# A change to a kernel

A Trainium2 kernel in Tile. Each change is traced through the code before it is run; then its result is given, and at the end why.

## The inputs

From the reference program:

~~~python
D_MODEL = 1024
BATCH = 1
SEQ = 1024
DEPTH = 1
DEC_BATCH = 8
DEC_SEQ = 4
PAST_LEN = 256
PAGE_SIZE = 128
DA_DK = 64
DA_DV = 2 * DA_DK
DA_HEADS = D_MODEL // DA_DV
DA_QK_W = 2 * DA_HEADS * DA_DK
DA_V_W = DA_HEADS * DA_DV
RET_HEADS = 4
RET_DK = D_MODEL // RET_HEADS
RET_DV = D_MODEL // RET_HEADS
RET_QK_W = RET_HEADS * RET_DK
RET_V_W = RET_HEADS * RET_DV
RET_CHUNK = 128
RET_THETA = 10000.0
IN_WIDTHS = (DA_QK_W, DA_QK_W, DA_V_W, RET_QK_W, RET_QK_W, RET_V_W, RET_V_W, D_MODEL, D_MODEL)
W_IN_COLS = sum(IN_WIDTHS)
Q_BLOCK = 128
D_FF = 2816
HALF_STEP = 0.5
ROPE_THETA = 10000.0
NORM_EPS = 1e-6
SUBLN_EPS = 1e-5
GN_EPS = 1e-5
N_MOD = 9
NEG_INF = -1e30
kernel_name = 'hybrid_diffattn_retention_macaron_step'
~~~

The reference program's inputs, by name, type and shape:

~~~text
x_prompt: float32 [1, 1024, 1024]
x_sample: float32 [8, 4, 1024]
cache_k: float32 [1, 20, 128, 16, 64]
cache_v: float32 [1, 20, 128, 8, 128]
state_ret: float32 [1, 8, 4, 256, 256]
page_table: int32 [8, 2]
c_prompt: float32 [1, 1024]
c_sample: float32 [8, 1024]
ada_w: float32 [1, 1024, 9216]
ada_b: float32 [1, 9216]
norm_ffn1: float32 [1, 1024]
norm_mix: float32 [1, 1024]
norm_ffn2: float32 [1, 1024]
ffn1_w_in: float32 [1, 1024, 5632]
ffn1_w_out: float32 [1, 2816, 1024]
ffn2_w_in: float32 [1, 1024, 5632]
ffn2_w_out: float32 [1, 2816, 1024]
w_in: float32 [1, 1024, 9216]
w_out: float32 [1, 1024, 1024]
lam_q1: float32 [1, 64]
lam_k1: float32 [1, 64]
lam_q2: float32 [1, 64]
lam_k2: float32 [1, 64]
subln_g: float32 [1, 128]
ret_norm_g: float32 [1, 1024]
norm_final: float32 [1024]
~~~

## The kernel

This version passes the check below. Parts that the changes do not touch are left out, as marked.

~~~python
import math
from contextlib import ExitStack
from itertools import chain, islice
import numpy as np
import concourse.bass as bass
import concourse.tile as tile
from concourse import mybir
from concourse.masks import make_identity
F32 = mybir.dt.float32
F32R = mybir.dt.float32r
I32 = mybir.dt.int32
AF = mybir.ActivationFunctionType
ALU = mybir.AluOpType
AX = mybir.AxisListType
PSUM = bass.MemoryType.PSUM
DRAM = bass.MemoryType.DRAM
P = 128
HR, QR = 528, 264
D = 1024
KT = 8
SEQ = 1024
NB, TS = 8, 4
NS = NB * TS
ROWS = SEQ + NS
RB = 352
NRB = 3
AHEAD = 5
SC = RB - NS
DFF = 2816
CHUNKS = [[0, 1], [2, 3, 4, 5], [6, 7, 8, 9], [10, 11, 12, 13], [14, 15, 16, 17], [18, 19, 20, 21]]
CHUNKS2 = [[0, 1], [2, 3, 4, 5], [6, 7, 8, 9], [10, 11, 12, 13], [14, 15, 16, 17], [18, 19], [20, 21]]
PAST = 256
LAM_INIT = 0.8 - 0.6 * math.exp(-0.3 * 0)
RH = 4
C_DK, C_EPS6, C_EPS5, C_N0, C_TRI, C_MASK, C_N = 0, 32, 33, 34, 34, 418, 546
S_MSK, S_SELD, S_CV, S_DKS, S_MC, S_SUM, S_BCM, S_DQ, S_N = 0, 64, 96, 98, 102, 110, 142, 174, 302
def _tables():
    f = np.float32
    pos = np.concatenate([np.arange(SEQ), PAST + np.tile(np.arange(TS), NB)]).astype(f)
# ... lines 40 to 42 left out
    cosd = np.tile(np.cos(ang), (4, 1)).astype(f)
# ... lines 44 to 79 left out
    tt = np.tile(np.arange(TS, dtype=np.float64), NB)
# ... lines 81 to 84 left out
    sm[:64, S_SUM:S_SUM + 32] = np.tile(np.eye(32, dtype=f), (2, 1))
# ... lines 86 to 91 left out
def build(tc, i):
    nc = tc.nc
    V, S, T, G = nc.vector, nc.scalar, nc.tensor, nc.gpsimd
# ... lines 95 to 97 left out
    def pool(stack, name, bufs=1, **kw):
        if kw.get("space") is not DRAM:
            kw["reuse_waits"] = "tile"
        return stack.enter_context(tc.tile_pool(name=name, bufs=bufs, **kw))
    def f(ap):
        return ap.bitcast(F32)
# ... lines 104 to 108 left out
    def psum(mm, aux, big, stay=False):
        if banks[0]:
            banks[0][0].close()
        if not stay:
            if bigs[0]:
                bigs[0][0].close()
            es = ExitStack()
            bigs[0] = (es, pool(es, "psb", space=PSUM), big)
        es = ExitStack()
        banks[0] = (es, pool(es, "ps", space=PSUM), mm, aux)
    psum(3, 3, 1)
    def mm_ps(name):
        return banks[0][1].tile([P, 512], F32, tag="mm", name=name, bufs=banks[0][2])
    def aux_ps(name):
        return banks[0][1].tile([P, 512], F32, tag="aux", name=name, bufs=banks[0][3])
    def big_ps(name):
        return bigs[0][1].tile([P, 1024], F32, tag="big", name=name, bufs=bigs[0][2])
    xd = dr.tile([KT * P, ROWS], F32, name="xd")
    gd = [dr.tile([P, ROWS], F32, name=f"gd{k}") for k in range(DFF // P)]
    od = [dr.tile([P, SEQ], F32, name=f"od{k}") for k in range(KT)]
    rd = [dr.tile([P, SEQ], F32, name=f"rd{k}") for k in range(KT)]
    ud = [dr.tile([P, SEQ], F32, name=f"ud{k}") for k in range(KT)]
    md = [dr.tile([2 * P, SEQ], F32, name=f"md{k}") for k in range(KT // 2)]
    ident = cp.tile([P, P], F32, name="ident")
    make_identity(nc, ident)
    ones = cp.tile([P, P], F32, name="ones")
    V.memset(ones[:], 1.0)
    cm = cp.tile([P, C_N0], F32, name="cm")
# ... lines 137 to 139 left out
    pgt = cp.tile([1, 16], I32, name="pgt")
    ld(out=pgt[:], in_=i["page_table"].rearrange("b n -> (b n)").unsqueeze(0))
    idx = []
    def page_index():
        n = len(idx)
        idx.append(nc.sync.value_load(pgt[0:1, n:n + 1], min_val=0, max_val=i["cache_k"].shape[1] - 1))
    hh = [act.tile([P, ROWS], F32R, name=f"hh{k}") for k in range(KT)]
    hl = [act.tile([P, ROWS], F32R, name=f"hl{k}") for k in range(KT)]
    def acth(out, in_, scale=1.0):
        if isinstance(scale, float):
            S.activation(out, in_, AF.Copy, scale=scale)
        else:
            S.activation(out, in_, AF.Identity, scale=scale)
    def split(h, l, src, scale=1.0, eng=None):
        acth(h, src, scale)
        if eng is G:
            for a in range(0, h.shape[1], 2):
                G.tensor_tensor(out=l[:, a:a + 2, :], in0=src[:, a:a + 2, :], in1=f(h)[:, a:a + 2, :], op=ALU.subtract)
        elif isinstance(scale, float) and scale == 1.0:
            (eng or V).tensor_tensor(out=l, in0=src, in1=f(h), op=ALU.subtract)
        else:
            V.scalar_tensor_tensor(out=l, in0=src, scalar=scale, in1=f(h), op0=ALU.mult, op1=ALU.subtract)
    def rbs(rb):
        return slice(rb * RB, (rb + 1) * RB)
    class W:
        def __init__(self, stack, raw, parts, eng=None, **kw):
            self.name = f"w{W.n}"
            W.n += 1
            self.p = pool(stack, self.name, **kw)
            self.raw, self.parts, self.eng = raw, parts, eng
        def load(self, src, k, c, name):
            raw = self.p.tile([P, k, c], F32, tag="wr", name=name + "r", bufs=self.raw)
            ld(out=raw[:], in_=src.rearrange("(k p) c -> p k c", p=P))
            return raw
        def out(self, k, c, name):
            return (self.p.tile([P, k, c], F32R, tag="wh", name=name + "h", bufs=self.parts),
                    self.p.tile([P, k, c], F32R, tag="wl", name=name + "l", bufs=self.parts))
        def get(self, src, k, c, name):
            raw = self.load(src, k, c, name)
            h, l = self.out(k, c, name)
            split(h[:], l[:], raw[:], eng=self.eng)
            return h, l
        def pair(self, src, name, interleaved):
            raws = [self.load(src[kh * 512:(kh + 1) * 512, :], 4, 256, f"{name}{kh}") for kh in range(2)]
            a = self.out(8, P, name + "a")
            b = self.out(8, P, name + "b")
            for kh, raw in enumerate(raws):
                ks = slice(kh * 4, kh * 4 + 4)
                for j, (h, l) in enumerate((a, b)):
                    v = raw[:, :, j::2] if interleaved else raw[:, :, j * P:(j + 1) * P]
                    split(h[:, ks, :], l[:, ks, :], v, eng=self.eng)
            return a, b
    W.n = 0
    behind = [None]
    def mm3(out, ws, xs, first=True, last=True, **kw):
        n = len(ws)
        for j, ((wh, wl_), (xh, xl)) in enumerate(zip(ws, xs)):
            T.matmul(out, wh, xh, start=first and j == 0, stop=False, **kw)
            T.matmul(out, wh, xl, start=False, stop=False, **kw)
            behind[0] = T.matmul(out, wl_, xh, start=False, stop=last and j == n - 1, **kw).ins
    def unit_g(w, rb, name):
        p_ = mm_ps(name)
        h, l = w
        for a in (0, 4):
            mm3(p_[:, :RB], [(h[:, k, :], l[:, k, :]) for k in range(a, a + 4)],
                [(hh[k][:, rbs(rb)], hl[k][:, rbs(rb)]) for k in range(a, a + 4)], first=a == 0, last=a == 4)
            if a == 0:
                yield
        return p_
    def unit(w, rb, name):
        return run(unit_g(w, rb, name))
    def step(side):
        at = behind[0]
        if at is None:
            return next(side, None)
        with tc.issue_after(at):
            next(side, None)
        behind[0] = at
    def weave(main, side, ratio):
        due = 0.0
        for _ in main:
            due += ratio
            while due >= 1.0:
                due -= 1.0
                step(side)
        for _ in side:
            pass
    def zeros(t):
        m, n = t.shape
        V.tensor_scalar(out=t[:], in0=ones[:m, 0:1].to_broadcast([m, n]), scalar1=0.0, scalar2=None, op0=ALU.mult)
    vT = cp.tile([P, 113], F32, name="vT")
    cs = cp.tile([P, KT, 18], F32R, name="cs")
    csf = cp.tile([P, KT, 9], F32, name="csf")
    with tc.tile_pool(name="init", bufs=1) as ip:
        vec = ip.tile([P, P], F32, name="vec")
# ... lines 235 to 243 left out
        c9 = ip.tile([9, D], F32, name="c9")
# ... lines 245 to 252 left out
    subg = cp.tile([P, 1], F32, name="subg")
    V.tensor_scalar(out=subg[:], in0=vT[:, 112:113], scalar1=(1.0 - LAM_INIT) * 0.5, scalar2=None, op0=ALU.mult)
    retg = cp.tile([P, KT], F32, name="retg")
    V.tensor_scalar(out=retg[:], in0=gret, scalar1=0.25, scalar2=None, op0=ALU.mult)
    nlam = cp.tile([P, 1], F32, name="nlam")
    with tc.tile_pool(name="lam", bufs=1) as lp:
        lv = lp.tile([P, 4, 64], F32, name="lv")
        for j, n in enumerate(("lam_q1", "lam_k1", "lam_q2", "lam_k2")):
            ld(out=lv[:, j, :], in_=i[n][0].partition_broadcast(P))
        pr = lp.tile([P, 2, 64], F32, name="pr")
        for j in range(2):
            V.tensor_tensor(out=pr[:, j, :], in0=lv[:, 2 * j, :], in1=lv[:, 2 * j + 1, :], op=ALU.mult)
        sm_ = lp.tile([P, 2], F32, name="sm_")
        V.tensor_reduce(out=sm_[:], in_=pr[:], op=ALU.add, axis=AX.X)
        le = lp.tile([P, 2], F32, name="le")
# ... lines 268 to 270 left out
    RY = 3
    rsq = pool(root, "rsq")
    def rsqrt_cols(sums, scale, eps, name):
        m, n = sums.shape
        x, h, a, y = (rsq.tile([P, 8], F32, tag=f"r{c}", name=f"r{c}{name}", bufs=2)[:m, :n] for c in "xhay")
# ... lines 276 to 283 left out
        for _ in range(3):
# ... lines 285 to 296 left out
    def rsqrt_s(src, n, scale, eps, name):
        p_ = aux_ps(f"rs{name}")
        for j, a in enumerate(src):
            T.matmul(p_[:, :n], ones[:], a, start=j == 0, stop=j == len(src) - 1)
        r = rsq.tile([P, RB], F32, tag="rr", name=f"rr{name}")
        S.activation(r[:, :n], p_[:, :n], AF.Sqrt, bias=eps, scale=scale)
        V.reciprocal(out=r[:, :n], in_=r[:, :n])
        return r
    def run(g):
        while True:
            try:
                next(g)
            except StopIteration as e:
                return e.value
    mods = {}
    def quarter(o):
        return ident[:].rearrange("p (q x) -> p q x", x=32)[:, :, o:o + 9]
    def ada(w, vectors):
        todo = [(v, u, kq) for v in vectors for u in range(2) for kq in range(4)]
        def load(n):
            (j, _, _, whole), u, kq = todo[n]
            c0 = j * D + u * 512
            return (w.load if whole else w.get)(i["ada_w"][0][kq * 256:(kq + 1) * 256, c0:c0 + 512], 2, 512, f"ada{j}_{u}_{kq}")
        def finish(pa, j, kind, g, whole, u):
            pt, t = pa[:, 512:], mods[j]
            T.matmul(pt[:, :36], ab[:], quarter(0) if whole else pick[:], start=True, stop=True)
            tv = t[:, 4 * u:4 * u + 4, :]
            b = vT[:, j * 8 + 4 * u:j * 8 + 4 * u + 4].unsqueeze(2).to_broadcast([P, 4, 9])
            V.tensor_tensor(out=tv, in0=pt[:, :36].rearrange("p (k v) -> p k v", v=9), in1=b, op=ALU.add)
            if kind == "scale":
                V.scalar_tensor_tensor(out=tv, in0=tv, scalar=1.0,
                                       in1=g[:, 4 * u:4 * u + 4].unsqueeze(2).to_broadcast([P, 4, 9]),
                                       op0=ALU.add, op1=ALU.mult)
            elif kind == "half":
                V.tensor_scalar(out=tv, in0=tv, scalar1=0.5, scalar2=None, op0=ALU.mult)
        nxt, ready = load(0), None
        yield
        for n, ((j, kind, g, whole), u, kq) in enumerate(todo):
# ... lines 335 to 337 left out
            if kq == 0:
                m = 9 if whole else 18
                if u == 0:
                    mods[j] = (xp if j < 5 else cp).tile([P, KT, 9], F32, name=f"mod{j}")
# ... lines 342 to 354 left out
    def bc(m, k):
        return m[:, k, 1:9].unsqueeze(2).to_broadcast([P, NB, TS])
    def sumsq(tp, x, rb, acc):
        for k in range(KT):
            if k < 2:
                S.activation(acc[k], x[k][:, rbs(rb)], AF.Square)
            else:
                sq = tp.tile([P, RB], F32, tag="sq", name=f"sq{rb}_{k}", bufs=2)
                S.activation(sq[:], x[k][:, rbs(rb)], AF.Square)
                (V if k % 2 else G).tensor_tensor(out=acc[k % 2], in0=acc[k % 2], in1=sq[:], op=ALU.add)
    def norm(tp, X, rb, mods, gs, sh, tt=None):
        acc = [tp.tile([P, RB], F32, tag=f"acc{j}", name=f"acc{j}_{rb}") for j in range(2)]
# ... lines 367 to 372 left out
        if n < RB:
            dsh = tp.tile([P, KT, 9], F32, tag="dsh", name=f"dsh{rb}")
            V.tensor_tensor(out=dsh[:], in0=sh[:], in1=sh[:, :, 0:1].to_broadcast([P, KT, 9]), op=ALU.subtract)
            xs = tp.tile([P, KT, NS], F32, tag="nxs", name=f"nxs{rb}")
# ... lines 377 to 379 left out
        for k in range(KT):
            t = (tt or tp).tile([P, RB], F32, tag="t", name=f"nt{rb}_{k}", bufs=4)
# ... lines 382 to 392 left out
    def acth_b(out, in_, bias):
        S.activation(out, in_, AF.Identity, bias=bias)
    def residual(tp, x, k, rb, p_, gt):
        residual_at(tp, x, k, rb * RB, RB, p_, gt)
    def residual_at(tp, x, k, c0, wd, p_, gt):
        n = min(wd, SEQ - c0)
        V.scalar_tensor_tensor(out=x[k][:, c0:c0 + n], in0=p_[:, :n], scalar=gt[:, k, 0:1], in1=x[k][:, c0:c0 + n],
                               op0=ALU.mult, op1=ALU.add)
        if n < wd:
            t = tp.tile([P, NS], F32, tag="rs", name=f"rs{k}", bufs=2)
            xs = x[k][:, SEQ:]
            V.tensor_tensor(out=t[:].rearrange("p (b t) -> p b t", t=TS),
                            in0=p_[:, n:wd].rearrange("p (b t) -> p b t", t=TS), in1=bc(gt, k), op=ALU.mult)
            V.tensor_tensor(out=xs, in0=xs, in1=t[:], op=ALU.add)
    def ffn_plain(w, tp, win, fts, lead, pre, back=iter(()), more=iter(()), quiet=0):
        ws = {}
        for q, rb in [(q, rb) for q0 in range(0, len(fts), lead) for rb in range(NRB)
# ... lines 410 to 418 left out
            s_ = tp.tile([P, RB], F32, tag="t", name=f"silu{ft}_{rb}", bufs=4)
# ... lines 420 to 425 left out
    def half(k, c):
        return tuple(t[k][:, c * HR:(c + 1) * HR] for t in (hh, hl))
    def quarters(stack, **kw):
        p_ = pool(stack, "gx", **kw)
        return [[tuple(p_.tile([P, HR], F32R, name=f"g{n}{c}{k}") for n in "hl") for k in range(4)] for c in range(3)]
    def sums(ta, gx):
        def less(a, b, tag, name):
            t = ta.tile([P, HR], F32, tag=tag, name=name, bufs=2)
            u = ta.tile([P, HR], F32, tag="p5", name=name + "u")
            V.tensor_tensor(out=t[:], in0=f(a[0]), in1=f(b[0]), op=ALU.subtract)
            V.tensor_tensor(out=u[:], in0=f(a[1]), in1=f(b[1]), op=ALU.subtract)
            V.tensor_tensor(out=t[:], in0=t[:], in1=u[:], op=ALU.add)
            return t
# ... lines 439 to 449 left out
    def last_sum(ta, gx):
        for k in range(4):
            b21, t2 = half(4 + k, 0), gx[1][k]
            t = ta.tile([P, HR], F32, tag="u2", name=f"t4_{k}", bufs=2)
            u = ta.tile([P, HR], F32, tag="p5", name=f"t4_{k}u")
            V.tensor_tensor(out=t[:], in0=f(b21[0]), in1=f(t2[0][:]), op=ALU.subtract)
            V.tensor_tensor(out=u[:], in0=f(b21[1]), in1=f(t2[1][:]), op=ALU.subtract)
            V.tensor_tensor(out=t[:], in0=t[:], in1=u[:], op=ALU.add)
            split(*half(k, 1), t[:])
            yield
    def ffn_seven(w, ta, gx, win, fts, once, more=iter(()), per=0):
# ... lines 461 to 463 left out
        X_, Q_, Y_ = range(3)
# ... lines 465 to 467 left out
        def weights(ft):
# ... lines 469 to 471 left out
            def two(src, name):
                t = w.p.tile([P, 8, P], F32R, tag=("wh", "wl")[n_slot[0] % 2], name=f"{name}{ft}", bufs=w.parts)
                n_slot[0] += 1
                split(t[:, 0:4, :], t[:, 4:8, :], src)
                return t[:, 0:4, :], t[:, 4:8, :]
            def s_(in0, in1, op, name):
                t = ta.tile([P, 4, P], F32, tag="s", name=f"{name}{ft}", bufs=3)
                V.tensor_tensor(out=t[:], in0=in0, in1=in1, op=op)
                return t[:]
# ... lines 481 to 492 left out
        for ft in fts:
            p = [[banks[0][1].tile([P, 512], F32, tag=f"s{n}{s}", name=f"{n}{ft}_{s}", bufs=1) for s in range(2)]
                 for n in "xqy"]
            p1, u2 = (ta.tile([P, HR], F32, tag=n, name=f"{n}_{ft}", bufs=2) for n in ("p1", "u2"))
            p5, sa = (ta.tile([P, HR], F32, tag=n, name=f"{n}_{ft}") for n in ("p5", "sa"))
# ... lines 498 to 535 left out
    def ffn_out(w, tp, x, wout, gt, after, chunks, reload, bridge=iter(()), more=iter(())):
        def parts(t, ci, q):
            return t[(4 if ci % 2 == 0 else 0) + q]
        def stage(ci):
            for q, ft in enumerate(chunks[ci]):
                if ci == 0:
                    for c in range(2):
                        r = w.p.tile([P, 8, P], F32, tag="wr", name=f"gr{ft}{c}", bufs=w.raw)[:].rearrange("p k c -> p (k c)")[:, :HR]
                        ld(out=r, in_=gd[ft][:, c * HR:(c + 1) * HR])
                        split(*half(4 + 2 * q + c, 0), r)
                else:
                    r = tp.tile([P, ROWS], F32, tag="gr", name=f"gr{ft}", bufs=2)
                    ld(out=r[:], in_=gd[ft][:, :])
                    split(parts(hh, ci, q)[:], parts(hl, ci, q)[:], r[:])
                yield
        assert len(chunks[0]) == 2
        run(stage(0))
        for ci, fs in enumerate(chunks):
# ... lines 554 to 557 left out
            def one(wt, o, rb):
                p_ = aux_ps(f"po{ci}_{o}_{rb}")
                cc = (o * P) % cw
                ws = [(wt[0][:, q, cc:cc + P], wt[1][:, q, cc:cc + P]) for q in range(nf)]
                if ci == 0:
                    c, s = divmod(rb, 2)
                    mm3(p_[:, :QR], ws, [tuple(t[4 + 2 * q + c][:, s * QR:(s + 1) * QR] for t in (hh, hl)) for q in range(nf)])
                    residual_at(tp, x, o, rb * QR, QR, p_, gt())
                else:
                    mm3(p_[:, :RB], ws, [tuple(parts(t, ci, q)[:, rbs(rb)] for t in (hh, hl)) for q in range(nf)])
                    residual(tp, x, o, rb, p_, gt())
            if ci < len(chunks) - 1:
                for ct in range(nf):
                    step(more)
                    wt = w.get(rows[:, ct * cw:(ct + 1) * cw], nf, cw, f"wo{ci}_{ct}")
                    if ci == 0 and ct == 0:
                        reload()
                    for o in range(ct * cw // P, (ct + 1) * cw // P):
# ... lines 576 to 580 left out
            else:
                wts = [w.get(rows[:, ct * cw:(ct + 1) * cw], nf, cw, f"wo{ci}_{ct}") for ct in range(nf)]
                todo = iter(())
                for rb in range(NRB):
                    for o in range(KT):
                        one(wts[o * P // cw], o, rb)
                        if rb == NRB - 1 and o == BO:
                            step(bridge)
                        if o == 2:
# ... lines 590 to 611 left out
    LEAD = 2
    NG = (3, 5, 7)
    NN = 1
    MB = 2
    MC = (6, 7, 8, 9)
    WE = V
    XL = (1, 10)
    XK = 4
    RN = 26
    RU = 0.72
    RD = 1.5
    PQ = 0
    BO = 4
    BE = V
    lower = ExitStack()
    w = W(lower, 2, 4)
    bridge = []
    with ExitStack() as sc, ExitStack() as sb_:
        xp = pool(sc, "x1", side="right")
        ab = xp.tile([P, P], F32, name="ab")
        V.memset(ab[:], 0.0)
        pick = xp.tile([P, 4, 9], F32, name="pick")
        V.tensor_tensor(out=pick[:], in0=quarter(0), in1=quarter(9), op=ALU.add)
        xs1, tas, gx = ExitStack(), ExitStack(), []
        X = pool(xs1, "xa", side="right").tile([P, KT, ROWS], F32, name="X")
        tn = pool(xs1, "n1", side="right")
        tp = pool(sc, "t1")
        with ExitStack() as s2:
            xq = pool(s2, "xn")
            w0 = W(s2, 4, 2)
            for rt in range(9):
                n = P if rt < 8 else NS
                xn = xq.tile([P, D], F32, tag="xn", name=f"xn{rt}", bufs=3)
# ... lines 645 to 656 left out
            run(todo)
        w2 = W(sc, 1, 1)
        more = ada(w2, [(2, "half", None, False), (4, "scale", gmix, False), (3, "shift", None, False), (5, "gate", None, False),
                        (7, "scale", gff2, False), (6, "shift", None, False), (8, "half", None, False)])
        def keep1(X, rb, eng):
            eng(out=xd[:, rbs(rb)].rearrange("(k p) c -> p k c", p=P), in_=X[:, :, rbs(rb)])
        def entry():
            yield from norm(tn, X, 2, mods, 1, 0, tp)
            for rb in range(NRB):
                keep1(X, rb, st)
            xs1.close()
            gx.extend(quarters(tas, side="right"))
            gx.append(pool(tas, "ta", side="right"))
        def back():
            while not gx:
                yield
            yield from sums(gx[3], gx)
        def rv_pair(r):
            return w.pair(win[:, 5120 + r * 256:5120 + (r + 1) * 256], f"rv{r}", False)
        def to_ret():
            yield
            w.eng = BE
            bridge.append(rv_pair(0))
        win1 = i["ffn1_w_in"][0]
        todo = back()
        ffn_plain(w, tp, win1, [0, 1, 2], LEAD, {(0, 0): norm(tn, X, 1, mods, 1, 0, tp), (PQ, 1): entry()}, todo, more, LEAD)
        for _ in todo:
            pass
        psum(0, 0, 1, True)
        ffn_seven(w, gx[3], gx, win1, list(range(3, DFF // P)), last_sum(gx[3], gx), more, 2)
        tas.close()
        psum(3, 3, 1, True)
        X1 = pool(sb_, "xb", side="right").tile([P, KT, ROWS], F32, name="X1")
        x = [X1[:, k, :] for k in range(KT)]
        def reload():
            for k in range(KT):
                ld(out=x[k], in_=xd[k * P:(k + 1) * P, :])
        def after1(tp, rb):
            yield from norm(tp, X1, rb, mods, 4, 3)
            keep1(X1, rb, st if rb == 2 else ld)
        ffn_out(w, pool(sb_, "t1b", side="right"), x, i["ffn1_w_out"][0], lambda: mods[2], after1, CHUNKS, reload, to_ret(), more)
        for _ in more:
            pass
    late = ExitStack()
    sp = pool(late, "samp", side="right")
    gbs, ors = (sp.tile([P, KT, NS], F32, name=n) for n in ("gbs", "ors"))
    rets, rxs = ExitStack(), ExitStack()
    with ExitStack() as left:
        w.eng = G
        up = pool(left, "retu")
        srp = pool(rets, "rets", side="right")
        rp = pool(rets, "ret", side="right")
        rx = pool(rxs, "retx", side="right")
        cosr = up.tile([P, ROWS], F32, name="cosr")
        sinr = up.tile([P, ROWS], F32, name="sinr")
        ld(out=cosr[:], in_=i["t_rot"][2])
        ld(out=sinr[:], in_=i["t_rot"][3])
        tri = up.tile([P, 384], F32, name="tri")
        ld(out=tri[:], in_=i["t_main"][:, C_TRI:C_TRI + 384])
        rq, rk, rv = (rx.tile([P, 2, ROWS], F32, name=n) for n in ("rq", "rk", "rv"))
        def c2(n, o, w_):
            return cs2[:n, o - S_DKS:o - S_DKS + w_]
        def sample_tiles():
            cs2 = srp.tile([P, S_N - S_DKS], F32, name="cs2")
            ld(out=cs2[:], in_=i["t_samp"][:, S_DKS:])
            QX = [srp.tile([P, 544], F32R, name=f"qx{u}") for u in range(2)]
            P96 = srp.tile([96, 64], F32R, name="P96")
            for q in QX + [P96]:
                zeros(q)
            return cs2, QX, P96
        def rope_pair(ws, r, rb, name):
            pe = yield from unit_g(ws[0], rb, f"{name}e{rb}")
            yield
            po = yield from unit_g(ws[1], rb, f"{name}o{rb}")
            c, s_ = cosr[:, rbs(rb)], sinr[:, rbs(rb)]
            for j, (p0, p1, op) in enumerate(((pe, po, ALU.subtract), (po, pe, ALU.add))):
                t = up.tile([P, RB], F32, tag="rt", name=f"{name}t{rb}{j}", bufs=2)
                o = r[:, j, rbs(rb)]
                V.tensor_tensor(out=t[:], in0=p1[:, :RB], in1=s_, op=ALU.mult)
                V.tensor_tensor(out=o, in0=p0[:, :RB], in1=c, op=ALU.mult)
                V.tensor_tensor(out=o, in0=o, in1=t[:], op=op)
            yield
        def values(ws, r, rb):
            for j, ww in enumerate(ws):
                p_ = yield from unit_g(ww, rb, f"rv{r}{j}{rb}")
                S.activation(rv[:, j, rbs(rb)], p_[:, :RB], AF.Copy)
                yield
# ... lines 744 to 761 left out
        def ret_gates(r):
            va, vb = w.pair(win[:, 6144 + r * 256:6144 + (r + 1) * 256], f"rg{r}", False)
            for j, ww in enumerate((va, vb)):
                k = 2 * r + j
                for rb in range(NRB):
                    n = SC if rb == NRB - 1 else RB
                    p_ = yield from unit_g(ww, rb, f"rg{r}{j}{rb}")
                    t = up.tile([P, RB], F32, tag="rt", name=f"rgt{r}{j}{rb}", bufs=2)
# ... lines 770 to 775 left out
        def ret_stream(r):
            so = rp.tile([P, 2, 256], F32, tag="so", name=f"so{r}")
            prev = None
            for c in range(4):
                cs_ = slice(c * 256, (c + 1) * 256)
                def rt(tag, shape, dt=F32, bufs=1):
                    return rp.tile(shape, dt, tag=tag, name=f"{tag}{r}_{c}", bufs=bufs)
# ... lines 783 to 801 left out
                psc = aux_ps(f"psc{r}{c}")
                for j, (o0, q0) in enumerate(((0, 0), (256, P))):
                    n = 256 - q0
                    js = slice(j * P, (j + 1) * P)
# ... lines 806 to 813 left out
                U = big_ps(f"U{r}{c}")
# ... lines 815 to 846 left out
        def ret_sample(r):
            def t_(name, shape, dt=F32, bufs=1):
                return srp.tile(shape, dt, tag="s" + name, name=f"s{name}{r}", bufs=bufs)
            nat = []
            for src, n in ((rk, "k"), (rv, "v")):
# ... lines 852 to 857 left out
                else:
                    V.tensor_copy(out=dst[:], in_=pt[:NS, :256])
                nat.append(dst)
            kf, vf = nat
            K96, V96 = t_("K96", [96, 256], F32R), t_("V96", [96, 256], F32R)
# ... lines 863 to 890 left out
            for b in range(NB):
                sr = srp.tile([P, 2, 256], F32, tag="sst", name=f"st{r}{b}", bufs=4)
                ld(out=sr[:], in_=i["state_ret"][0, b, r].rearrange("(p i) v -> p i v", i=2))
                sh_ = srp.tile([P, 2, 256], F32R, tag="ssth", name=f"sth{r}{b}", bufs=1)
                sl_ = srp.tile([P, 2, 256], F32R, tag="sstl", name=f"stl{r}{b}", bufs=1)
                split(sh_[:], sl_[:], sr[:], G4[r])
                km = srp.tile([96, 256], F32R, tag="skm", name=f"km{r}{b}", bufs=1)
# ... lines 898 to 905 left out
                X_ = aux_ps(f"srx{r}{b}")
                for q in range(2):
                    for j, s_ in enumerate((sh_, sl_)):
                        T.matmul(X_[:64, :256], QX[q][:, b * 64:(b + 1) * 64], s_[:, q, :],
                                 start=q == 0 and j == 0, stop=b > 0 and q == 1 and j == 1)
                if b == 0:
                    T.matmul(X_[:64, :256], P96[:], V96[:], start=False, stop=True)
# ... lines 913 to 924 left out
        for r in range(RH):
# ... lines 926 to 931 left out
            side = chain(stream, sample)
    rxs.close()
    lower.close()
    KP = 3
    KVO = 3
    DST = 52
    DA_PS = (2, 2, 2)
    RATIO = 5
    def da_sample(q_):
        def t_(name, shape, dt=F32, bufs=1, tag=None):
            return q_.tile(shape, dt, tag=tag or name, name=name, bufs=bufs)
# ... lines 943 to 955 left out
        AS = [(t_(f"ash{u}", [P, 544], F32R), t_(f"asl{u}", [P, 544], F32R)) for u in range(2)]
# ... lines 957 to 962 left out
        O = big_ps("so")
        yield
        def front(g, B, vraw, vn):
# ... lines 966 to 968 left out
            if B == 0:
                for u in range(2):
                    split(KTb[u][0][:, :, 256:], KTb[u][1][:, :, 256:], ks[:, hs, :])
                vn.append((t_(f"vnh{g}", [NS, 256], F32R, tag="vnh"), t_(f"vnl{g}", [NS, 256], F32R, tag="vnl")))
                pt = aux_ps(f"vn{g}")
                for h in range(2):
# ... lines 975 to 983 left out
            for j in range(4):
# ... lines 985 to 989 left out
                for r_, cache in ((kr_, i["cache_k"]), (vr_, i["cache_v"])):
                    for pg in range(2):
                        ld(out=r_[:, pg, :], in_=cache[0][bass.ds(idx[2 * b + pg], 1)].rearrange("o s c d -> s (o c d)")[:, hc])
                vraw.append(vr_)
                pt = aux_ps(f"kpt{nm}")
                for h in range(2):
# ... lines 996 to 1011 left out
            V.tensor_tensor(out=co[:], in0=co[:], in1=cvec[:], op=ALU.mult)
            dm = t_(f"sdm{g}{B}", [P, 32], bufs=2, tag="sdm")
            V.tensor_scalar(out=dm[:], in0=cs2[:, S_SELD:S_SELD + 32], scalar1=co[:], scalar2=None, op0=ALU.mult)
            yield
            pa = aux_ps(f"spa{g}{B}")
            for pg in range(2):
                T.matmul(pa[:, pg * 32:(pg + 1) * 32], pe[:, pg * P:(pg + 1) * P], dm[:], start=True, stop=True)
            T.matmul(pa[:NS, 64:96], pe[:, 256:288], dm[:], start=True, stop=True)
            def slots(t, pg):
                return t[:, :528].rearrange("p (j x) -> p j x", x=132)[:, :, pg * 64 + B * 16:]
# ... lines 1022 to 1030 left out
        def back(g, B, vraw, vn):
            a = AS[B]
            Og = O[:64, g * 256:(g + 1) * 256]
            for j in range(4):
# ... lines 1035 to 1038 left out
                mm3(Og, [(a[0][:, j * P + pg * 64:j * P + pg * 64 + 64], a[1][:, j * P + pg * 64:j * P + pg * 64 + 64]) for pg in range(2)],
                    [(vh[:, pg, :], vl[:, pg, :]) for pg in range(2)], first=B == 0 and j == 0, last=False)
                yield
            if B == 0:
# ... lines 1043 to 1079 left out
        rr = rsqrt_s([sq[:].rearrange("p a b -> p (a b)")], 256, 1.0 / P, eps5, "so")[:, :256]
        V.scalar_tensor_tensor(out=qs[:].rearrange("p a b -> p (a b)"), in0=oas[:].rearrange("p a b -> p (a b)"),
                               scalar=subg[:], in1=rr, op0=ALU.mult, op1=ALU.mult)
    with ExitStack() as left, ExitStack() as right:
        gp = pool(left, "gates")
        w = W(left, 2, 2, G)
        up = pool(left, "dau")
        cosd = up.tile([P, ROWS], F32, name="cosd")
        sind = up.tile([P, ROWS], F32, name="sind")
        ld(out=cosd[:], in_=i["t_rot"][0])
        ld(out=sind[:], in_=i["t_rot"][1])
        mask = up.tile([P, P], F32, name="mask")
        ld(out=mask[:], in_=i["t_main"][:, C_MASK:C_MASK + P])
        rq, rk, rv = (up.tile([P, ROWS], F32, name=n) for n in ("daq", "dak", "dav"))
        def rope_half(r, c0, name):
            ww = w.get(win[:, c0:c0 + P], 8, P, name)
            for rb in range(NRB):
                p_ = yield from unit_g(ww, rb, f"{name}p{rb}")
                xs = up.tile([P, RB], F32, tag="xs", name=f"{name}x{rb}", bufs=2)
# ... lines 1099 to 1101 left out
                t = up.tile([P, RB], F32, tag="xt", name=f"{name}t{rb}", bufs=1)
# ... lines 1103 to 1108 left out
        def qkv(h):
            page_index()
            page_index()
            yield from rope_half(rk, 1024 + h * P, f"k{h}")
            yield from rope_half(rq, h * P, f"q{h}")
            ww = w.get(win[:, 2048 + h * P:2048 + (h + 1) * P], 8, P, f"v{h}")
            for rb in range(NRB):
                p_ = yield from unit_g(ww, rb, f"v{h}p{rb}")
                S.activation(rv[:, rbs(rb)], p_[:, :RB], AF.Copy)
                yield
        ends = {}
        def attention(h):
            hc = slice(h * P, (h + 1) * P)
            st0 = dp.tile([P, SEQ], F32R, tag="st0", name=f"st0_{h}")
            st1 = dp.tile([P, SEQ], F32R, tag="st1", name=f"st1_{h}")
            kk0 = dp.tile([P, SEQ], F32R, tag="kk0", name=f"kk0_{h}")
            kk1 = dp.tile([P, SEQ], F32R, tag="kk1", name=f"kk1_{h}")
            kl0 = dp.tile([P, SEQ], F32R, tag="kl0", name=f"kl0_{h}")
            kl1 = dp.tile([P, SEQ], F32R, tag="kl1", name=f"kl1_{h}")
# ... lines 1128 to 1139 left out
            vh = dp.tile([P, 8, P], F32R, tag="vh", name=f"vh_{h}")
            vl = dp.tile([P, 8, P], F32R, tag="vl", name=f"vl_{h}")
            for hf in range(2):
# ... lines 1143 to 1146 left out
                ko = dp.tile([P, 4, P], F32, tag="kvo", name=f"ko{h}{hf}", bufs=KVO)
# ... lines 1148 to 1153 left out
                vo = dp.tile([P, 4, P], F32, tag="kvo", name=f"vo{h}{hf}", bufs=KVO)
# ... lines 1155 to 1159 left out
            def scores(sb, A):
                for qb in (2 * sb, 2 * sb + 1):
                    wd = (qb + 1) * P
                    qc = slice(qb * P, (qb + 1) * P)
                    rs = dp.tile([P, 2], F32, tag="rs", name=f"rs{h}_{qb}", bufs=3)
                    pr = []
                    for c, (s_, k_, l_) in enumerate(((st0, kk0, kl0), (st1, kk1, kl1))):
# ... lines 1167 to 1172 left out
                        mx = dp.tile([P, 1], F32, tag="mx", name=f"mx{h}_{qb}{c}", bufs=3)
                        V.tensor_reduce(out=mx[:], in_=ss[:, :wd], op=ALU.max, axis=AX.X, negate=True)
                        pt = dp.tile([P, SEQ], F32, tag="P", name=f"P{h}_{qb}{c}", bufs=4)
                        S.activation(pt[:, :wd], ss[:, :wd], AF.Exp, bias=mx[:], accum_out=rs[:, c:c + 1])
                        pr.append(pt)
                        if c == 0:
                            yield
# ... lines 1180 to 1185 left out
                    V.scalar_tensor_tensor(out=pr[0][:, :wd], in0=pr[1][:, :wd], scalar=rs[:, 1:2],
                                           in1=pr[0][:, :wd], op0=ALU.mult, op1=ALU.add)
                    A.append(pr[0])
                    yield
            def values(sb, A):
                po = aux_ps(f"o{h}_{sb}")
                parts_ = []
                for kp in range(sb + 1):
# ... lines 1194 to 1200 left out
                    ah = dp.tile([P, 512], F32R, tag="ah", name=f"ah{h}_{sb}{kp}", bufs=2)
                    al = dp.tile([P, 512], F32R, tag="al", name=f"al{h}_{sb}{kp}", bufs=2)
# ... lines 1203 to 1209 left out
                sq = dp.tile([P, 256], F32, tag="osq", name=f"osq{h}_{sb}")
# ... lines 1211 to 1231 left out
            A = [[] for _ in range(4)]
            l2 = dp.tile([P, 8], F32, tag="l2", name=f"l2_{h}", bufs=2)
            on = dp.tile([P, SEQ], F32, tag="on", name=f"on{h}")
            for sb in range(5):
                two = [scores(sb, A[sb])] if sb < 4 else []
                if sb == 0 and h:
                    two.append(ends[h - 1])
                if sb:
                    two.append(values(sb - 1, A[sb - 1]))
                while two:
                    for g in list(two):
# ... lines 1243 to 1251 left out
        def gates(h):
            M = gp.tile([P, SEQ], F32, tag="M", name=f"M{h}")
            ws = {}
            for g, rb in ([(g, rb) for g in (1, 0) for rb in range(NRB)] if h < 7 else
                          [(g, rb) for rb in range(NRB) for g in (1, 0)]):
                if g not in ws:
                    c0 = (7168, 8192)[g] + h * P
                    ws[g] = w.get(win[:, c0:c0 + P], 8, P, f"g{h}_{g}")
                n = SC if rb == NRB - 1 else RB
                r0 = rb * RB
                rc = slice(r0, r0 + n)
                p_ = yield from unit_g(ws[g], rb, f"gp{h}_{g}{rb}")
                t = gp.tile([P, RB], F32, tag="gt", name=f"gt{h}_{g}{rb}", bufs=2)
                S.activation(t[:], p_[:, :RB], AF.Tanh, scale=0.5)
                ov = gp.tile([P, RB], F32, tag="gv", name=f"gv{h}_{g}{rb}", bufs=2)
                if g == 0:
                    for _ in ends[h]:
                        pass
                (st if h == 7 else ld)(out=ov[:, :n], in_=(od, rd)[g][h][:, rc])
                if g == 0:
                    V.scalar_tensor_tensor(out=ov[:, :n], in0=t[:, :n], scalar=1.0, in1=ov[:, :n], op0=ALU.add, op1=ALU.mult)
                    G.tensor_tensor(out=M[:, rc], in0=M[:, rc], in1=ov[:, :n], op=ALU.add)
                    st(out=md[h // 2][h % 2 * P:(h % 2 + 1) * P, rc], in_=M[:, rc])
                    if n < RB:
                        V.tensor_scalar(out=gas[:, h, :], in0=t[:, n:], scalar1=1.0, scalar2=None, op0=ALU.add)
                else:
                    uv = gp.tile([P, RB], F32, tag="gu", name=f"gu{h}_{g}{rb}", bufs=2)
                    (st if h == 7 else ld)(out=uv[:, :n], in_=ud[h][:, rc])
                    G.tensor_tensor(out=ov[:, :n], in0=ov[:, :n], in1=uv[:, :n], op=ALU.mult)
                    V.scalar_tensor_tensor(out=M[:, rc], in0=t[:, :n], scalar=1.0, in1=ov[:, :n], op0=ALU.add, op1=ALU.mult)
                    if n < RB:
                        V.scalar_tensor_tensor(out=gbs[:, h, :], in0=t[:, n:], scalar=1.0, in1=gbs[:, h, :],
                                               op0=ALU.add, op1=ALU.mult)
                yield
        weave(qkv(0), side, RD)
        rets.close()
        sp = pool(late, "samp2", side="right")
        qs, ks, vs, gas = (sp.tile([P, KT, NS], F32, name=n) for n in ("qs", "ks", "vs", "gas"))
# ... lines 1290 to 1292 left out
        for h in range(8):
# ... lines 1294 to 1297 left out
            if h < 7:
                main.append(qkv(h + 1))
            weave(chain(*main), side, DST / (n + 18 * (h < 7)))
        right.close()
        psum(3, 3, 1)
        def to_wout():
            def merged(n0, n1):
                for n_ in range(n0, n1):
                    rb, k = divmod(n_, KT // 2)
                    n = SC if rb == NRB - 1 else RB
                    rc = slice(rb * RB, rb * RB + n)
                    for j in range(2):
                        split(hh[2 * k + j][:, rc], hl[2 * k + j][:, rc], ms[n_][:, j, :n])
                    if len(ms) < NRB * KT // 2:
                        mload()
            w.eng = WE
            for n, _ in enumerate(gates(7)):
                if n in MC:
                    merged(MC.index(n), MC.index(n) + 1)
                yield
            merged(len(MC), 4)
            left.close()
            w2 = W(xs2, 2, 3)
            xp = pool(xs2, "x2")
            X = xp.tile([P, KT, ROWS], F32, name="Y")
            x.extend(X[:, k, :] for k in range(KT))
            wo.append(X)
            wo.append(w2)
            yield
            def xload(rb, behind=None):
                for k in range(0, KT, XK):
                    if behind is not None:
                        V.tensor_copy(out=X[:, k, rb * RB:rb * RB + 1], in_=behind)
                    st(out=X[:, k:k + XK, rbs(rb)], in_=xd[k * P:(k + XK) * P, rbs(rb)].rearrange("(k p) c -> p k c", p=P))
            xload(0)
            order = [(0, 0)]
            for o in range(1, KT):
                order += [(o, 0), (o - 1, 1)]
            for j, (o, rb) in enumerate(order + [(KT - 1, 1)]):
                if rb == 0:
                    ws[o] = w2.get(w_out[:, o * P:(o + 1) * P], 8, P, f"wo{o}")
                p_ = yield from unit_g(ws[o], rb, f"wop{o}_{rb}")
                residual(None, x, o, rb, p_, mods[5])
                yield
                if j in (0, 8):
                    merged(4 if j == 0 else 8, 8 if j == 0 else 12)
                if j in XL:
                    xload(XL.index(j) + 1, p_[:, :1])
        w_out = i["w_out"][0]
        last, tail, xs2, x, wo, ws = ExitStack(), ExitStack(), ExitStack(), [], [], {}
        sx = ExitStack()
        sd = pool(sx, "sd", side="right")
        ms = []
        def mload():
            rb, k = divmod(len(ms), KT // 2)
            n = SC if rb == NRB - 1 else RB
            m = sd.tile([P, 2, RB], F32, tag="m", name=f"m{k}_{rb}", bufs=MB)
            st(out=m[:, :, :n], in_=md[k][:, rb * RB:rb * RB + n].rearrange("(k p) c -> p k c", p=P))
            ms.append(m)
        for _ in range(MB):
            mload()
        weave(to_wout(), da_sample(sd), RATIO)
        sx.close()
        X, w = wo
        w3 = W(last, 3, 3, side="right")
        tp2 = pool(last, "t2", side="right")
        tp = pool(tail, "wo", side="right")
        V.tensor_tensor(out=ors[:], in0=ors[:], in1=gbs[:], op=ALU.mult)
        V.tensor_tensor(out=gas[:], in0=gas[:], in1=qs[:], op=ALU.mult)
        V.tensor_tensor(out=ors[:], in0=ors[:], in1=gas[:], op=ALU.add)
        for k in range(KT):
            split(hh[k][:, SEQ:], hl[k][:, SEQ:], ors[:, k, :])
        def keep(rb):
            st(out=xd[:, rbs(rb)].rearrange("(k p) c -> p k c", p=P), in_=X[:, :, rbs(rb)])
        for n, o in enumerate((5, 6, 7, 0, 1, 2, 3, 4)):
            if n > 2:
                w.eng = G if n in NG else None
                ws[o] = w.get(w_out[:, o * P:(o + 1) * P], 8, P, f"wo2{o}")
            p_ = unit(ws[o], 2, f"wop{o}_2")
            residual(tp, x, o, 2, p_, mods[5])
            if n in (NN, NN + 2):
                run(norm(tp, X, (n - NN) // 2, mods, 7, 6))
                keep((n - NN) // 2)
        w.eng = None
        xs3, tas, gx = ExitStack(), ExitStack(), []
        def final():
            yield from norm(tp, X, 2, mods, 7, 6)
            keep(2)
            tail.close()
            xs2.close()
            gx.extend(quarters(xs3))
            gx.append(pool(tas, "ta", side="right"))
    with last:
        with ExitStack() as s2:
            fin, accf = [], []
            def after2(tp, rb):
                if not fin:
                    fin.append(pool(s2, "fin", side="right"))
                    gbc = fin[0].tile([P, D], F32, name="gbc")
                    ld(out=gbc[:], in_=i["norm_final"].partition_broadcast(P))
                    accf.extend(fin[0].tile([P, ROWS], F32, name=f"accf{j}") for j in range(2))
                    fin.append(gbc)
                fp, gbc = fin
                sumsq(tp, x, rb, [a[:, rbs(rb)] for a in accf])
# ... lines 1402 to 1404 left out
                pm = mm_ps(f"ym{rb}")
                for j, rc in enumerate(rows):
                    for q, a in enumerate(accf):
                        T.matmul(pm[:, j:j + 1], a[:, rc], ones[:, 0:1], start=q == 0, stop=q == 1)
                cols = rsqrt_cols(pm[:, :len(rts)], 1.0 / D, 1e-6, f"y{rb}")
                for j, (rt_, rc) in enumerate(zip(rts, rows)):
                    yo = fp.tile([P, D], F32, tag="yo", name=f"yo{rt_}", bufs=3)
                    for hf in range(2):
                        pt = (aux_ps if rb == 2 and hf else mm_ps)(f"yt{rt_}_{hf}")
                        for q in range(4):
                            T.transpose(pt[:, q * P:(q + 1) * P], x[hf * 4 + q][:, rc], ident[:])
                        hc = slice(hf * 512, (hf + 1) * 512)
                        if hf and rt_ < 8:
                            S.activation(yo[:, hc], pt[:], AF.Copy, scale=cols[:, j:j + 1])
                            G.tensor_tensor(out=yo[:, hc], in0=yo[:, hc], in1=gbc[:, hc], op=ALU.mult)
# ... lines 1420 to 1426 left out
            def back():
                yield from sums(gx[3], gx)
# ... lines 1429 to 1434 left out
            ffn_seven(w3, gx[3], gx, win2, list(range(2, DFF // P)), last_sum(gx[3], gx))
            tas.close()
            xs3.close()
            psum(3, 3, 1, True)
            X = pool(s2, "x3").tile([P, KT, ROWS], F32, name="Z")
            x = [X[:, k, :] for k in range(KT)]
            def reload2():
                for k in range(KT):
                    ld(out=x[k], in_=xd[k * P:(k + 1) * P, :])
            ffn_out(w3, pool(s2, "t3"), x, i["ffn2_w_out"][0], lambda: mods[8], after2, CHUNKS2, reload2)
    late.close()
    banks[0][0].close()
    bigs[0][0].close()
    root.close()
_INS = ["x_prompt", "x_sample", "cache_k", "cache_v", "state_ret", "page_table", "c_prompt", "c_sample", "ada_w", "ada_b",
        "norm_ffn1", "norm_mix", "norm_ffn2", "ffn1_w_in", "ffn1_w_out", "ffn2_w_in", "ffn2_w_out", "w_in", "w_out",
        "lam_q1", "lam_k1", "lam_q2", "lam_k2", "subln_g", "ret_norm_g", "norm_final"]
_OUTS = [("y_prompt", (1, 1024, 1024)), ("y_sample", (8, 4, 1024)), ("k_prompt", (1, 1, 1024, 16, 64)),
         ("v_prompt", (1, 1, 1024, 8, 128)), ("state_ret_prompt", (1, 1, 4, 256, 256)),
         ("k_sample", (1, 8, 4, 16, 64)), ("v_sample", (1, 8, 4, 8, 128)), ("state_ret_sample", (1, 8, 4, 256, 256))]
def kernel(**inputs):
# ... lines 1456 to 1461 left out
    for n, a in feeds.items():
        arrays[n] = a
        aps[n] = nc.dram_tensor(n, a.shape, mybir.dt.from_np(a.dtype), kind="ExternalInput").ap()
    for n, shape in _OUTS:
        aps[n] = nc.dram_tensor(n, shape, F32, kind="ExternalOutput").ap()
# ... lines 1467 to 1471 left out
~~~

## The check

Each version is built for the chip and then run in the instruction-level simulator with its race detector on. The run must end, and the outputs must be finite and agree with the reference within bounds. A version can fail by a data race, a semaphore race, a deadlock, NaN or inf, wrong values, a read of memory that it has not written, or a refusal by the build. The simulator fills memory that was never written with NaN and refuses most reads of bytes that still belong to an earlier tile. Tile gives a tile its slot at its first write; tiles of one tag take their slots in the order in which the code first writes them, while other ready work may be reordered; a deadlock over slots is found when the kernel is built. The race detector takes semaphore waits and drains, with what follows from them, as order. Queue order serves between TensorE's matmuls and transposes, except in the row-tile case below; on another engine it does not order a compute instruction's write after an earlier compute instruction's read, whatever the distance. It also counts as data races, when nothing orders them, two engines on one PSUM bank and 32-partition quadrant, reads included; two matmuls from different row tiles of one tiling mode into one bank and quadrant; and two Pool instructions in which different Q7 cores both read or both write the same 16 partitions, the cores being counted from each operand's start partition. A wait on an engine's compute instruction covers its earlier compute instructions. Most reads of SBUF or PSUM bytes last written under another tensor's name are refused, padding included.

## Change 1, to the kernel above

~~~diff
--- before.py
+++ after.py
@@ -1012,7 +1012,8 @@
             V.tensor_tensor(out=co[:], in0=co[:], in1=cvec[:], op=ALU.mult)
             dm = t_(f"sdm{g}{B}", [P, 32], bufs=2, tag="sdm")
             V.tensor_scalar(out=dm[:], in0=cs2[:, S_SELD:S_SELD + 32], scalar1=co[:], scalar2=None, op0=ALU.mult)
-            yield
+            for _ in range(3):
+                yield
             pa = aux_ps(f"spa{g}{B}")
             for pg in range(2):
                 T.matmul(pa[:, pg * 32:(pg + 1) * 32], pe[:, pg * P:(pg + 1) * P], dm[:], start=True, stop=True)
@@ -1080,9 +1081,10 @@
         rr = rsqrt_s([sq[:].rearrange("p a b -> p (a b)")], 256, 1.0 / P, eps5, "so")[:, :256]
         V.scalar_tensor_tensor(out=qs[:].rearrange("p a b -> p (a b)"), in0=oas[:].rearrange("p a b -> p (a b)"),
                                scalar=subg[:], in1=rr, op0=ALU.mult, op1=ALU.mult)
+    ring = ExitStack()
+    w = W(ring, 2, 2, G)
     with ExitStack() as left, ExitStack() as right:
         gp = pool(left, "gates")
-        w = W(left, 2, 2, G)
         up = pool(left, "dau")
         cosd = up.tile([P, ROWS], F32, name="cosd")
         sind = up.tile([P, ROWS], F32, name="sind")
@@ -1314,15 +1316,15 @@
             for n, _ in enumerate(gates(7)):
                 if n in MC:
                     merged(MC.index(n), MC.index(n) + 1)
+                if n == 9:
+                    ws[0] = w.get(w_out[:, :P], 8, P, "wo0")
                 yield
             merged(len(MC), 4)
             left.close()
-            w2 = W(xs2, 2, 3)
             xp = pool(xs2, "x2")
             X = xp.tile([P, KT, ROWS], F32, name="Y")
             x.extend(X[:, k, :] for k in range(KT))
             wo.append(X)
-            wo.append(w2)
             yield
             def xload(rb, behind=None):
                 for k in range(0, KT, XK):
@@ -1330,12 +1332,10 @@
                         V.tensor_copy(out=X[:, k, rb * RB:rb * RB + 1], in_=behind)
                     st(out=X[:, k:k + XK, rbs(rb)], in_=xd[k * P:(k + XK) * P, rbs(rb)].rearrange("(k p) c -> p k c", p=P))
             xload(0)
-            order = [(0, 0)]
-            for o in range(1, KT):
-                order += [(o, 0), (o - 1, 1)]
-            for j, (o, rb) in enumerate(order + [(KT - 1, 1)]):
-                if rb == 0:
-                    ws[o] = w2.get(w_out[:, o * P:(o + 1) * P], 8, P, f"wo{o}")
+            order = [(0, 0), (1, 0), (0, 1), (1, 1)] + [(o, rb) for o in range(2, KT) for rb in range(2)]
+            for j, (o, rb) in enumerate(order):
+                if rb == 0 and o:
+                    ws[o] = w.get(w_out[:, o * P:(o + 1) * P], 8, P, f"wo{o}")
                 p_ = yield from unit_g(ws[o], rb, f"wop{o}_{rb}")
                 residual(None, x, o, rb, p_, mods[5])
                 yield
@@ -1358,7 +1358,7 @@
             mload()
         weave(to_wout(), da_sample(sd), RATIO)
         sx.close()
-        X, w = wo
+        X = wo[0]
         w3 = W(last, 3, 3, side="right")
         tp2 = pool(last, "t2", side="right")
         tp = pool(tail, "wo", side="right")
@@ -1369,8 +1369,8 @@
             split(hh[k][:, SEQ:], hl[k][:, SEQ:], ors[:, k, :])
         def keep(rb):
             st(out=xd[:, rbs(rb)].rearrange("(k p) c -> p k c", p=P), in_=X[:, :, rbs(rb)])
-        for n, o in enumerate((5, 6, 7, 0, 1, 2, 3, 4)):
-            if n > 2:
+        for n, o in enumerate((6, 7, 0, 1, 2, 3, 4, 5)):
+            if n > 1:
                 w.eng = G if n in NG else None
                 ws[o] = w.get(w_out[:, o * P:(o + 1) * P], 8, P, f"wo2{o}")
             p_ = unit(ws[o], 2, f"wop{o}_2")
@@ -1385,6 +1385,7 @@
             keep(2)
             tail.close()
             xs2.close()
+            ring.close()
             gx.extend(quarters(xs3))
             gx.append(pool(tas, "ta", side="right"))
     with last:
~~~

### Trace

1. The diff, in order.
 - Hunk 1 (`front`): one `yield` between the `dm` write and `aux_ps(f"spa{g}{B}")` becomes three. Tags `sdm` (2 slots) and `aux` (3 banks) sit around it.
 - Hunk 2: `w = W(ring, 2, 2, G)` is built before `left`, on its own stack, so its pool lies under `gates` and `dau` instead of between them. Tags `wr`, `wh`, `wl` have 2 slots each.
 - Hunk 3 (`to_wout`): at n == 9 of `gates(7)`, `ws[0]` is fetched from `w`. The `w2 = W(xs2, 2, 3)` pool and its `wo` entry go.
 - Hunk 4: the order of the 16 (o, rb) units changes, and weights come from `w`.
 - Hunk 5: `X = wo[0]`; `w` stays the ring.
 - Hunk 6: the tail's order is now 6, 7, 0..5, with refetch from n = 2.
 - Hunk 7: `ring.close()` after `xs2.close()` in `final`.

2. Hunk 1. Does `front` hold a PSUM bank across the new yields that someone else needs? On the printed lines `pa` is allocated after them, and `pe` and `dm` are matmul operands, so they are in SBUF. `to_wout` takes only `mm` banks through `unit_g`, never `aux`. The loop that drives `front` and `back` is in left-out lines of `da_sample`, and so are parts of `front`; whether it counts yields is not shown. `weave` ends with `for _ in side: pass`, so extra yields are drained in any case. The printed lines show only a shifted interleaving. In it Tile derives the waits from accesses, and `dm` keeps two slots with its reader in the same generator.

3. Hunk 2, pool nesting. The left side now holds `w`, then `gates`, then `dau`. `left.close()` frees the upper two, and `w` stays below. `pool(xs2, "x2")` then lands above `w`. In `final`, `xs2.close()` precedes `ring.close()`, so the stack unwinds from the top, and `quarters(xs3)` comes after both. `sd`, `t2`, `wo` and `w3` are on the right side and do not interleave with these. The order closes.

4. Space. A [P, 8, P] F32 tile is 4 KiB per partition. Ring `w` is (2 + 2·2)·4 = 24 KiB; the removed `w2` was (2 + 3·2)·4 = 32 KiB. During attention the same three pools are live in another order. During the output projection the left side shrinks by 8 KiB. After `ring.close()` it is as before. There is no growth.

5. Hunk 3, slots. For h == 7 `gates` runs rb0 g1, rb0 g0, rb1 g1, rb1 g0, rb2 g1, rb2 g0. Each trip yields once inside `unit_g` (after a == 0) and once at its end, so n runs 0..11. n = 1 ends rb0 g1, n = 7 ends rb1 g0, n = 8 is the middle of rb2 g1 and n = 9 its end. In `wh`/`wl`, g1 was written first and g0 second.
 Does `wo0` ask for a slot whose holder is still to be read? At n = 9 the last matmul with g1's weights has been emitted, so the holder's every reader precedes the request in code. `wo0` takes g1's slot, and g0 remains for the rb2 g0 trip at n = 10 and 11. At n = 8 this would have been a cycle, because the second half of the unit was still to come; at n = 9 it is not.
 Raw tiles: two `wr` slots, each read only by the `split` in its own `get`, so the third waits on an already emitted reader.

6. Names. `ws` inside `gates` is its own local dict with keys 1 and 0; the outer `ws` is set in the `last, tail, ...` line before `weave(to_wout(), ...)` starts, and so is `w_out`. `ws[0] = ...` is an item store, so no name becomes local. `w` in `to_wout` is the enclosing one, with `w.eng = WE` = V; `split` then takes the `(eng or V)` branch, VectorE on SBUF operands, as with `w2`'s None.

7. Hunk 4, slots by hand. The order is (0,0), (1,0), (0,1), (1,1), (2,0), (2,1), ..., (7,0), (7,1): 16 trips, j = 0..15.
 - j = 0: `wo0` is in slot A, fetched earlier; `if rb == 0 and o` skips it.
 - j = 1: `wo1` takes slot B, g0's, whose last reader was n = 11's trip.
 - j = 4: `wo2` takes A; `wo0`'s last reader was j = 2.
 - j = 6: `wo3` takes B; `wo1`'s last was j = 3.
 - j = 8: `wo4` takes A; `wo2` ended at j = 5.
 - j = 14: `wo7` takes B; `wo5` ended at j = 11.
 At the end A = wo6 and B = wo7. With the old staggered order two slots would not fit, since `(2,0)` stood before `(1,1)` with wo0's slot the only free one; the new order keeps at most two alive.

8. Data readiness under the new order. Block 0 of `hh`/`hl` is written by `merged(0..4)` before j = 0. Block 1 is needed first at j = 2; `merged(4, 8)` runs after j = 0. `xload(1, ...)` runs at j == 1, before the residual of j = 2 reads `X` there. Block 2 is merged at j = 8 and loaded at j = 10, and no unit in this loop has rb 2. `xload(2, p_[:, :1])` at j = 10 reads the live `p_` of (5,0) by VectorE, and the DMA then overwrites that column; Tile orders both. `residual(None, ...)` with rb ≤ 1 has n == wd, so `tp` is untouched.

9. Is `X` now over bytes of `gates` or `dau` still in use? `X` sits just above `w`, on bytes of pools closed after the last `gates(7)` trip. All pools there carry `reuse_waits="tile"`, so its first writers wait for the old tiles' accessors, all emitted earlier. `xload` fills each block wholly, 3·352 = 1056 columns, before it is read, so no stale name is read.

10. Hunk 6. n = 0 uses `ws[6]`, n = 1 uses `ws[7]`, both still held. n = 2 refetches o = 0 into A, wo6's slot, whose last reader was n = 0; n = 3 refetches o = 1 into B after n = 1. All of 6, 7, 0..5 are covered, so each row block of `X` gets its rb-2 residual once. `norm` of block 0 at n = 1 and block 1 at n = 3 overwrites other columns of `hh` than rb 2's units read. `NG` still selects n = 3, 5, 7; Pool reads SBUF there, a legal operand.

11. Hunk 7. Is `w` read after `ring.close()`? Its last printed use is the tail loop, then `w.eng = None`; `ffn_seven` and `ffn_out` take `w3`. The `ffn_plain` call of that stage is left out. `final` contains the close itself, so it runs after the tail.

12. Weighing. The riskiest new access is `wo0`'s write into g1's weight slot while `gates(7)` still has a trip to go; `if n == 9` falls at the end of the rb2 g1 trip, which closes it. Next is the two-slot ring through the 16 units, closed by the new `order`. The extra yields rest partly on an unprinted driver, with nothing printed against them. No fault was found; the forecast is a pass.

Verdict before the run: it passes the check (chance of passing: 86 in 100).

### Result

The version passed the check. It also gave the right result on a Trainium2 chip.

## Why change 1 passed

A near version deadlocked:

~~~text
DeadlockException: Deadlock detected!
Tile wo7h_24550 (needed by I-24552, InstActivation from kernel.py::150) is waiting for a slot of tag 'wh' of pool 'w3' (bufs=2); all of that tag's slots are held by wo5h_24382, wo6h_24492.
Tile wo21r_24890 (needed by I-24891, InstDMACopy from kernel.py::172) is waiting for a slot of tag 'wr' of pool 'w3' (bufs=2); all of that tag's slots are held by wo20r_24787, wo7r_24548.
Tile acc1_1_24826 (needed by I-24828, InstActivation from kernel.py::360) is waiting for a slot of tag 'acc1' of pool 'wo' (bufs=1); all of that tag's slots are held by acc1_0_24694.
[cut]
~~~

From that version to this one:

~~~diff
--- before.py
+++ after.py
@@ -1370,6 +1370,6 @@
         def keep(rb):
             st(out=xd[:, rbs(rb)].rearrange("(k p) c -> p k c", p=P), in_=X[:, :, rbs(rb)])
-        for n, o in enumerate((5, 6, 7, 0, 1, 2, 3, 4)):
-            if n > 2:
+        for n, o in enumerate((6, 7, 0, 1, 2, 3, 4, 5)):
+            if n > 1:
                 w.eng = G if n in NG else None
                 ws[o] = w.get(w_out[:, o * P:(o + 1) * P], 8, P, f"wo2{o}")
~~~

The place most likely to break is the handover from the `to_wout` loop to the tail. The ring is `W(ring, 2, 2, G)`, so `wh` has two slots. The loop ends with the weights of o = 6 and o = 7 in them, and the tail reads kept weights first: `(6, 7, 0, 1, 2, 3, 4, 5)` with `if n > 1`, so only 6 and 7 are taken unfetched. Their two readers come first, and o = 0 and o = 1 then refill the slots in turn.

The near version kept `(5, 6, 7, 0, 1, 2, 3, 4)` and `n > 2`, so `ws[5]` still had a reader in the tail, after the fetch of o = 7. Three weights had to live in two slots. Its message says this: wo7h waits for `wh` of pool `w3` (the fourth `W`, this ring), held by wo5h and wo6h. Likely the tail's read of o = 5 could not go ahead because its `mm` tile is first written after those of o = 7; the message does not name that link. The waits of wo21r and acc1_1 are likely consequences.

The rule, from the code and the message: a weight kept for the tail holds its slot until its last reader there. That version gave no program; this one passed the simulator and, separately, ran right on the chip.

The trace in hindsight. The forecast was right. Step 10 decided it, with step 7's end state A = wo6, B = wo7: only those two are read unfetched.

Step 7 is false in "With the old staggered order two slots would not fit": there (0,1) precedes (2,0), and (1,1) precedes (3,0), so at most two weights are alive within that loop. The third slot served the tail's kept o = 5.

Step 5's "this would have been a cycle" is unsupported: the second half of rb2 g1 adds to an already written bank and needs nothing of wo0, so likely no cycle; not run.

Step 12 therefore ranked wo0's fetch above the tail handover, where the near version broke.

Step 2 rested partly on left-out lines of `da_sample`; the result settles that doubt for the extra yields.

To carry over. When a weight ring loses slots, count the weights that a later loop reads without fetching them again, along with those alive inside the loop itself. Where a kept weight's read cannot go ahead of the last fetch, the number kept must fit the slots at that fetch.
